# Final FFN output projection and final norm rebuilt token-major, with a transposed residual, lazily split activations and new slot roles

A Trainium2 kernel in Tile, reviewed for correctness before it was run.

## The reference

~~~python
import jax, jax.numpy as jnp
from jax import lax
import numpy as np
D_MODEL = 1024
BATCH = 1
SEQ = 512
DEPTH = 2
HEAD_DIM = 64
RET_HEADS = 8
DIL_HEADS = 8
SB_HEADS = D_MODEL // HEAD_DIM
RET_WIDTH = RET_HEADS * HEAD_DIM
DIL_WIDTH = DIL_HEADS * HEAD_DIM
SB_WIDTH = SB_HEADS * HEAD_DIM
HYB_IN = 4 * RET_WIDTH + 3 * DIL_WIDTH
D_FF = 2816
BLOCK = 128
RET_CHUNK = 128
RET_ROPE_THETA = 10000.0
ROPE_THETA = 500000.0
ROPE_DIM = HEAD_DIM // 4
DILATED_PATTERNS = ((128, 1), (512, 4), (2048, 16))
NORM_EPS = 1e-6
GN_EPS = 1e-5
N_EVEN = (DEPTH + 1) // 2
N_ODD = DEPTH // 2
kernel_name = "hybrid_retention_dilated_stickbreaking_macaron"
def rms_norm(x, g):
    xf = x.astype(jnp.float32)
    y = xf * lax.rsqrt(jnp.mean(xf * xf, axis=-1, keepdims=True) + NORM_EPS)
    return (y * g.astype(jnp.float32)).astype(x.dtype)
def swiglu_ffn(x, g, w_in, w_out):
    h = rms_norm(x, g)
    gate, up = jnp.split(h @ w_in, 2, axis=-1)
    return (jax.nn.silu(gate) * up) @ w_out
def split_heads(t, n_heads):
    b, s, _ = t.shape
    return t.reshape(b, s, n_heads, HEAD_DIM).transpose(0, 2, 1, 3)
def merge_heads(t):
    b, h, s, dh = t.shape
    return t.transpose(0, 2, 1, 3).reshape(b, s, h * dh)
def rotary(x, rot_dim, theta):
    s = x.shape[-2]
    half = rot_dim // 2
    inv_freq = 1.0 / (theta ** (jnp.arange(half, dtype=jnp.float32) / half))
    ang = jnp.arange(s, dtype=jnp.float32)[:, None] * inv_freq[None, :]
    cos, sin = jnp.cos(ang), jnp.sin(ang)
    xr = x[..., :rot_dim].astype(jnp.float32)
    x1, x2 = xr[..., :half], xr[..., half:]
    rot = jnp.concatenate([x1 * cos - x2 * sin, x2 * cos + x1 * sin], axis=-1).astype(x.dtype)
    return jnp.concatenate([rot, x[..., rot_dim:]], axis=-1)
def retention_chunkwise(q, k, v):
    b, h, s, dk = q.shape
    c = RET_CHUNK
    nc = s // c
    out_dtype = v.dtype
    q, k, v = (t.astype(jnp.float32) for t in (q, k, v))
    k = k * (dk ** -0.5)
    log_g = jnp.log(1.0 - 2.0 ** (-5.0 - jnp.arange(h, dtype=jnp.float32)))
    i = jnp.arange(c, dtype=jnp.float32)
    diff = i[:, None] - i[None, :]
    decay_in = jnp.where(diff >= 0, jnp.exp(jnp.maximum(diff, 0.0)[None] * log_g[:, None, None]), 0.0)
    qc = q.reshape(b, h, nc, c, dk)
    kc = k.reshape(b, h, nc, c, dk)
    vc = v.reshape(b, h, nc, c, -1)
    scores = jnp.einsum('bhnid,bhnjd->bhnij', qc, kc) * decay_in[None, :, None]
    inner = jnp.einsum('bhnij,bhnje->bhnie', scores, vc)
    k_decay = jnp.exp((c - 1 - i)[None, :] * log_g[:, None])
    kv = jnp.einsum('bhnjd,bhnje->nbhde', kc * k_decay[None, :, None, :, None], vc)
    chunk_decay = jnp.exp(c * log_g)[None, :, None, None]
    def step(state, kv_n):
        return state * chunk_decay + kv_n, state
    _, state_prev = lax.scan(step, jnp.zeros_like(kv[0]), kv)
    q_decay = jnp.exp((i + 1)[None, :] * log_g[:, None])
    cross = jnp.einsum('bhnid,nbhde->bhnie', qc * q_decay[None, :, None, :, None], state_prev)
    return (inner + cross).reshape(b, h, s, -1).astype(out_dtype)
def head_group_norm(o, g):
    of = o.astype(jnp.float32)
    mu = jnp.mean(of, axis=-1, keepdims=True)
    var = jnp.mean(jnp.square(of - mu), axis=-1, keepdims=True)
    y = (of - mu) * lax.rsqrt(var + GN_EPS)
    y = y * g.astype(jnp.float32).reshape(o.shape[1], 1, o.shape[3])
    return y.astype(o.dtype)
def band_attention(q, k, v, n_back):
    *lead, l_len, dh = q.shape
    nb = l_len // BLOCK
    qb = q.reshape(*lead, nb, BLOCK, dh)
    def with_prev(t):
        tb = t.reshape(*lead, nb, BLOCK, dh)
        prev = jnp.concatenate([jnp.zeros_like(tb[..., :1, :, :]), tb[..., :-1, :, :]], axis=-3)
        return jnp.concatenate([prev, tb], axis=-2)
    kb, vb = with_prev(k), with_prev(v)
    s = jnp.einsum('...nqd,...nkd->...nqk', qb, kb).astype(jnp.float32) * (dh ** -0.5)
    dist = (jnp.arange(BLOCK)[:, None] + BLOCK) - jnp.arange(2 * BLOCK)[None, :]
    in_band = (dist >= 0) & (dist <= n_back)
    key_pos = jnp.arange(nb)[:, None] * BLOCK - BLOCK + jnp.arange(2 * BLOCK)[None, :]
    mask = in_band[None] & (key_pos >= 0)[:, None, :]
    s = jnp.where(mask, s, -jnp.inf)
    m = jnp.max(s, axis=-1, keepdims=True)
    p = jnp.exp(s - m)
    den = jnp.sum(p, axis=-1, keepdims=True)
    o = jnp.einsum('...nqk,...nkd->...nqd', p, vb.astype(jnp.float32)) / den
    lse = (m + jnp.log(den))[..., 0]
    return o.reshape(*lead, l_len, dh), lse.reshape(*lead, l_len)
def dilated_attention(q, k, v):
    b, h, s, dh = q.shape
    outs, lses = [], []
    for window, dil in DILATED_PATTERNS:
        mult = dil * BLOCK
        s_pad = -(-s // mult) * mult
        pad = ((0, 0), (0, 0), (0, s_pad - s), (0, 0))
        def by_residue(t):
            return jnp.pad(t, pad).reshape(b, h, s_pad // dil, dil, dh).transpose(0, 1, 3, 2, 4)
        o, lse = band_attention(by_residue(q), by_residue(k), by_residue(v), window // dil)
        outs.append(o.transpose(0, 1, 3, 2, 4).reshape(b, h, s_pad, dh)[:, :, :s])
        lses.append(lse.transpose(0, 1, 3, 2).reshape(b, h, s_pad)[:, :, :s])
    w = jax.nn.softmax(jnp.stack(lses, axis=0), axis=0)
    o = jnp.sum(w[..., None] * jnp.stack(outs, axis=0), axis=0)
    return o.astype(q.dtype)
def stick_breaking_attention(q, k, v):
    b, h, s, dh = q.shape
    nb = s // BLOCK
    kf, vf = k.astype(jnp.float32), v.astype(jnp.float32)
    key_pos = jnp.arange(s)
    def one_block(args):
        q_blk, blk = args
        z = jnp.einsum('bhqd,bhkd->bhqk', q_blk.astype(jnp.float32), kf) * (dh ** -0.5)
        q_pos = blk * BLOCK + jnp.arange(BLOCK)
        causal = key_pos[None, :] < q_pos[:, None]
        log_stay = jnp.where(causal, jax.nn.log_sigmoid(-z), 0.0)
        later = lax.cumsum(log_stay, axis=3, reverse=True) - log_stay
        a = jnp.where(causal, jnp.exp(jax.nn.log_sigmoid(z) + later), 0.0)
        return jnp.einsum('bhqk,bhkd->bhqd', a, vf)
    q_blocks = q.reshape(b, h, nb, BLOCK, dh).transpose(2, 0, 1, 3, 4)
    o = lax.map(one_block, (q_blocks, jnp.arange(nb)))
    return o.transpose(1, 2, 0, 3, 4).reshape(b, h, s, dh).astype(q.dtype)
def retention_dilated_mixer(x, norm_g, w_in, ret_gn, w_out):
    h = rms_norm(x, norm_g)
    proj = h @ w_in
    cuts = [RET_WIDTH, 2 * RET_WIDTH, 3 * RET_WIDTH, 4 * RET_WIDTH,
            4 * RET_WIDTH + DIL_WIDTH, 4 * RET_WIDTH + 2 * DIL_WIDTH]
    rq, rk, rv, rg, dq, dk, dv = jnp.split(proj, cuts, axis=-1)
    rq = rotary(split_heads(rq, RET_HEADS), HEAD_DIM, RET_ROPE_THETA)
    rk = rotary(split_heads(rk, RET_HEADS), HEAD_DIM, RET_ROPE_THETA)
    ret = retention_chunkwise(rq, rk, split_heads(rv, RET_HEADS))
    ret = merge_heads(head_group_norm(ret, ret_gn)) * jax.nn.silu(rg)
    dq = rotary(split_heads(dq, DIL_HEADS), ROPE_DIM, ROPE_THETA)
    dk = rotary(split_heads(dk, DIL_HEADS), ROPE_DIM, ROPE_THETA)
    dil = merge_heads(dilated_attention(dq, dk, split_heads(dv, DIL_HEADS)))
    return jnp.concatenate([ret, dil], axis=-1) @ w_out
def stick_breaking_mixer(x, norm_g, w_in, w_out):
    h = rms_norm(x, norm_g)
    q, k, v = jnp.split(h @ w_in, 3, axis=-1)
    o = stick_breaking_attention(split_heads(q, SB_HEADS), split_heads(k, SB_HEADS), split_heads(v, SB_HEADS))
    return merge_heads(o) @ w_out
def setup_inputs(seed: int = 0) -> dict:
    key = jax.random.key(seed)
    ks = jax.random.split(key, 16)
    f32 = jnp.float32
    def gain(k, shape):
        return 1.0 + 0.02 * jax.random.normal(k, shape, f32)
    def dense(k, shape, fan_in):
        return jax.random.normal(k, shape, f32) * (fan_in ** -0.5)
    return {
        'x': jax.random.normal(ks[0], (BATCH, SEQ, D_MODEL), f32),
        'ffn1_norm': gain(ks[1], (DEPTH, D_MODEL)),
        'ffn1_w_in': dense(ks[2], (DEPTH, D_MODEL, 2 * D_FF), D_MODEL),
        'ffn1_w_out': dense(ks[3], (DEPTH, D_FF, D_MODEL), D_FF),
        'mix_norm': gain(ks[4], (DEPTH, D_MODEL)),
        'ffn2_norm': gain(ks[5], (DEPTH, D_MODEL)),
        'ffn2_w_in': dense(ks[6], (DEPTH, D_MODEL, 2 * D_FF), D_MODEL),
        'ffn2_w_out': dense(ks[7], (DEPTH, D_FF, D_MODEL), D_FF),
        'hyb_w_in': dense(ks[8], (N_EVEN, D_MODEL, HYB_IN), D_MODEL),
        'ret_gn': gain(ks[9], (N_EVEN, RET_WIDTH)),
        'hyb_w_out': dense(ks[10], (N_EVEN, RET_WIDTH + DIL_WIDTH, D_MODEL), RET_WIDTH + DIL_WIDTH),
        'sb_w_in': dense(ks[11], (N_ODD, D_MODEL, 3 * SB_WIDTH), D_MODEL),
        'sb_w_out': dense(ks[12], (N_ODD, SB_WIDTH, D_MODEL), SB_WIDTH),
        'final_norm': gain(ks[13], (D_MODEL,)),
    }
def reference(x, ffn1_norm, ffn1_w_in, ffn1_w_out, mix_norm, ffn2_norm, ffn2_w_in, ffn2_w_out,
              hyb_w_in, ret_gn, hyb_w_out, sb_w_in, sb_w_out, final_norm):
    for layer in range(DEPTH):
        x = x + 0.5 * swiglu_ffn(x, ffn1_norm[layer], ffn1_w_in[layer], ffn1_w_out[layer])
        if layer % 2 == 0:
            e = layer // 2
            x = x + retention_dilated_mixer(x, mix_norm[layer], hyb_w_in[e], ret_gn[e], hyb_w_out[e])
        else:
            o = layer // 2
            x = x + stick_breaking_mixer(x, mix_norm[layer], sb_w_in[o], sb_w_out[o])
        x = x + 0.5 * swiglu_ffn(x, ffn2_norm[layer], ffn2_w_in[layer], ffn2_w_out[layer])
    return rms_norm(x, final_norm)
_drawn_inputs = setup_inputs
def setup_inputs(seed=0):
    import zlib
    import numpy as np
    out = dict(_drawn_inputs(seed))
    spreads = {}
    factors = {'ffn1_norm': 4.032, 'ffn2_norm': 5.363, 'ret_gn': 25.967, 'final_norm': 7.548}
    for name, (base, spread) in spreads.items():
        noise = np.random.default_rng([zlib.crc32(name.encode()), seed]).standard_normal(out[name].shape)
        drawn = base * np.exp(spread * noise) if base else spread * noise
        out[name] = __import__('jax').numpy.asarray(drawn.astype(out[name].dtype))
    for name, factor in factors.items():
        out[name] = (out[name] * factor).astype(out[name].dtype)
    return out
~~~

## The kernel before

This version passed the check below.

Parts that the change does not touch are left out, as marked.

~~~python
from contextlib import ExitStack
import numpy as np
import concourse.bass as bass
import concourse.tile as tile
from concourse import mybir
from concourse._compat import with_exitstack
F32 = mybir.dt.float32
F32R = mybir.dt.float32r
AF = mybir.ActivationFunctionType
ALU = mybir.AluOpType
P = 128
SEQ = 512
D = 1024
DFF = 2816
KC = D // P
FC = DFF // P
NB = SEQ // P
DH = 64
NEG = -1.0e30
NORM_EPS = 1e-6
GN_EPS = 1e-5
DIRECT = (6, 4, 4, 6)
@with_exitstack
def trunk(ctx: ExitStack, tc: tile.TileContext, a: dict, out: bass.AP):
    nc = tc.nc
    cpool = ctx.enter_context(tc.tile_pool(name="cpool", bufs=1))
    dram = ctx.enter_context(tc.tile_pool(name="dram", bufs=1, space=bass.MemoryType.DRAM))
    hpool = ctx.enter_context(tc.tile_pool(name="hpool", bufs=1))
    big = ctx.enter_context(tc.tile_pool(name="big", bufs=1))
    tmp = ctx.enter_context(tc.tile_pool(name="tmp", bufs=1))
    psum = ctx.enter_context(tc.tile_pool(name="psum", bufs=1, space=bass.MemoryType.PSUM))
    NSLOT = 43
    WSLOTS = list(range(10))
    roles, turn_of = {}, {}
    def give(**kw):
        for k, v in kw.items():
            roles[k], turn_of[k] = list(v), 0
    give(wraw=WSLOTS[:4], whl=WSLOTS[4:])
    home = {"h": list(range(10, 18))}
    def oldest(role):
        n = turn_of[role] % len(roles[role])
        return roles[role][n:] + roles[role][:n]
    def others():
        return [i for i in range(10, NSLOT) if i not in home["h"]]
    TMPS = {"t": 5, "tp": 2, "r": 1, "r2": 1, "c2": 3, "st": 3, "oo": 2}
    BANK = {"acc": 3, "po": 1, "att": 4}
# ... lines 47 to 50 left out
    def T(shape=(P, SEQ), dt=F32, tag="t"):
        return tmp.tile(list(shape), dt, tag=tag, name=nm(tag), bufs=TMPS[tag])
    def B(shape, dt, tag):
        slot = roles[tag][turn_of[tag] % len(roles[tag])]
        turn_of[tag] += 1
        return big.tile(list(shape), dt, tag=f"m{slot}", name=nm(tag), bufs=1)
    def PS(tag):
        return psum.tile([P, SEQ], F32, tag=tag, name=nm(tag), bufs=BANK[tag])
    def ACC():
        return PS("acc")
    def ATT():
        return PS("att")
    def f32(ap):
        return ap.bitcast(F32)
    act = {"set": None, "load": None, "used": []}
    nosync = mybir.DependencyInfo(mybir.DependencyClass.NoSync, mybir.DependencyReason.DATA)
    def act_set(name):
# ... lines 68 to 70 left out
        for i in act["used"]:
            tc.add_manual_dep(ld.ins, i.name, nosync, reason="table set order")
        act.update(set=name, load=ld.ins, used=[])
    def func(o, i, f, **kw):
        r = nc.scalar.activation(out=o, in_=i, func=f, **kw)
        tc.add_manual_dep(r.ins, act["load"].name, nosync, reason="table set order")
        act["used"].append(r.ins)
        return r
    LNEXP = "natural_log_exp_and_others"
    SILU = "silu_and_others"
    order = {"on": False, "last": None}
    def ordered(r):
        if order["on"] and order["last"] is not None:
            tc.add_manual_dep(r.ins, order["last"].name, nosync, reason="order on TensorE")
        order["last"] = r.ins
        return r
    def mm(*args, **kw):
        return ordered(nc.tensor.matmul(*args, **kw))
    def tr(*args, **kw):
        return ordered(nc.tensor.transpose(*args, **kw))
    def const(name, cols, dt=F32):
        t = cpool.tile([P, cols], F32, tag=name, name=name)
        nc.sync.dma_start(t, a[name])
        return t
    def const_r(name, cols, tag=None):
        t = cpool.tile([P, cols], F32R, tag=tag or name, name=name)
# ... lines 97 to 100 left out
    eps_n = cpool.tile([P, 1], F32, tag="eps_n", name="eps_n")
    nc.vector.memset(eps_n, NORM_EPS)
    one = cpool.tile([P, 1], F32, tag="one", name="one")
    nc.vector.memset(one, 1.0)
    def weight(src, cols):
        raw = B((P, 1024), F32, "wraw")
        hi, lo = (B((P, 1024), F32R, "whl")[:, :cols] for _ in range(2))
# ... lines 108 to 117 left out
    def centre(key):
# ... lines 119 to 126 left out
        centred[key] = dram.tile([P, 1024], F32, tag=name, name=name)
        nc.sync.dma_start(centred[key], raw)
    def cut_ahead(key, cols):
        hi, lo = weight(array_unit(key), cols)
        keep = dram.tile([P, 2, cols], F32, tag="cut_" + "_".join(map(str, key)), name="cut_" + "_".join(map(str, key)))
# ... lines 132 to 152 left out
    def unit(key, cols):
        if key in cut:
            return weight_cut(key, cols)
        return weight(centred.get(key, array_unit(key)), cols)
    def mm3(ps, w, col, rhs_hi, rhs_lo, first, last):
        h, l = w
        mm(ps, h[:, col:col + P], rhs_hi, start=first, stop=False)
# ... lines 160 to 167 left out
    hh = [None] * KC
    def rstd(ps, eps, eps_t, tag="t", n=SEQ):
        act_set(LNEXP)
        l = T()[:, :n]
# ... lines 172 to 174 left out
        b = T()[:, :n]
        nc.vector.scalar_tensor_tensor(out=b, in0=ps, scalar=eps, in1=r0, op0=ALU.add, op1=ALU.mult)
        nc.vector.scalar_tensor_tensor(out=b, in0=b, scalar=-0.5, in1=r0, op0=ALU.mult, op1=ALU.mult)
        r = T(tag=tag)[:, :n]
        nc.vector.scalar_tensor_tensor(out=r, in0=b, scalar=1.5, in1=r0, op0=ALU.add, op1=ALU.mult)
        return r
    def norm_h(c, gcol):
        g = gains[:, gcol + c:gcol + c + 1]
        if c == 0:
            give(h=home["h"])
        hh[c] = B((P, 2, SEQ), F32R, "h")
        hi, lo = hh[c][:, 0, :], hh[c][:, 1, :]
        nc.scalar.activation(out=hi, in_=x[c], func=AF.Copy, scale=g)
        nc.vector.scalar_tensor_tensor(out=lo, in0=x[c], scalar=g, in1=f32(hi), op0=ALU.mult, op1=ALU.subtract)
    def norm_sum(c, ss, sl=slice(0, SEQ)):
        if c == 0:
            nc.scalar.activation(out=ss[:, sl], in_=x[c][:, sl], func=AF.Square)
        else:
            s = T()[:, sl]
            nc.scalar.activation(out=s, in_=x[c][:, sl], func=AF.Square)
            nc.vector.tensor_add(out=ss[:, sl], in0=ss[:, sl], in1=s)
    pending = []
    def norm_chunk(c, gcol, ss):
        norm_h(c, gcol)
        if c < KC - 4:
            norm_sum(c, ss)
        else:
            pending.append((c, ss))
    def rsqrt(b):
        r0 = T()
        func(r0, b, AF.Ln)
        func(r0, r0, AF.Exp, scale=-0.5)
        nc.vector.tensor_mul(out=b, in0=b, in1=r0)
        nc.vector.scalar_tensor_tensor(out=b, in0=b, scalar=-0.5, in1=r0, op0=ALU.mult, op1=ALU.mult)
        nc.vector.scalar_tensor_tensor(out=b, in0=b, scalar=1.5, in1=r0, op0=ALU.add, op1=ALU.mult)
        return b
    def norm_r(ss, epsr=None):
        with tc.high_priority(offset=2 * FIRST):
            while pending:
                norm_sum(*pending.pop(0))
        ps = PS("po")
        mm(ps, ones_ms, ss, start=True, stop=True)
        r = rstd(ps, NORM_EPS, eps_n, "r")
        if epsr is not None:
            nc.vector.tensor_scalar(out=epsr, in0=ps, scalar1=NORM_EPS, scalar2=GN_EPS, op0=ALU.add, op1=ALU.mult)
        return r
    def norm_start():
        return hpool.tile([P, SEQ], F32, tag="ss", name=nm("ss"))
    def proj_steps(src, ps, w=None):
        w = w or (unit(src, D) if isinstance(src, tuple) else weight(src, D))
        for k in range(KC):
            mm3(ps, w, k * P, hh[k][:, 0, :], hh[k][:, 1, :], k == 0, k == KC - 1)
            yield
    def proj_tile(*args):
        for _ in proj_steps(*args):
            pass
    PIECES = ((0, 8), (8, 7), (15, 7))
    def out_tile(src, ps, us, sl=slice(0, SEQ), then=None, soon=0):
        for p0, m in PIECES:
            with tc.high_priority(offset=soon):
                w = weight(src[:, p0 * P:(p0 + m) * P], m * P)
            for j in range(m):
                f = p0 + j
                mm3(ps[:, sl], w, j * P, us[f][:, 0, sl], us[f][:, 1, sl], f == 0, f == FC - 1)
            if then:
                then(p0)
    def add_half(d, ps, sl=slice(0, SEQ)):
        nc.vector.scalar_tensor_tensor(out=x[d][:, sl], in0=ps[:, sl], scalar=0.5, in1=x[d][:, sl],
                                       op0=ALU.mult, op1=ALU.add)
    def out_ffn(w_out, us, gcol, ahead, n):
        ss = norm_start()
        act_set(LNEXP)
        for d in range(KC):
            ps = ACC()
            m = n * (d + 1) // (KC - 1) - n * d // (KC - 1) if d < KC - 1 else 0
            out_tile(w_out[d], ps, us, then=lambda p: ahead.pop(0)() if p in (0, 8, 15)[3 - m:] else None,
                     soon=0 if d else 2 * FIRST)
            add_half(d, ps)
            norm_chunk(d, gcol, ss)
        return ss
    def out_last(w_out, us, gcol):
        ss = norm_start()
        act_set(LNEXP)
        for d in range(KC - 1):
            ps = ACC()
            out_tile(w_out[d], ps, us, soon=0 if d else 2 * FIRST)
            add_half(d, ps)
            norm_sum(d, ss)
            nc.scalar.activation(out=x[d], in_=x[d], func=AF.Copy, scale=gains[:, gcol + d:gcol + d + 1])
        hw = SEQ // 2
        halves = [slice(h * hw, h * hw + hw) for h in range(2)]
        pr = [PS("po") if h else ATT() for h in range(2)]
        def tile_half(h, then):
            ps, d = ACC(), KC - 1
            out_tile(w_out[d], ps, us, halves[h], then)
            add_half(d, ps, halves[h])
            q = T()[:, :hw]
            nc.scalar.activation(out=q, in_=x[d][:, halves[h]], func=AF.Square)
            nc.scalar.activation(out=x[d][:, halves[h]], in_=x[d][:, halves[h]], func=AF.Copy,
                                 scale=gains[:, gcol + d:gcol + d + 1])
            return q
        def mean(h, s, first):
            mm(pr[h][:, :hw], ones_ms, s, start=first, stop=not first)
        def finish(h, q):
            mean(h, q, False)
            r = rstd(pr[h][:, :hw], NORM_EPS, eps_n, "r", hw)
            for c in range(0, KC, 2):
                y = T(tag="tp" if c % 4 == 0 else "c2")
                for i in range(2):
                    nc.vector.tensor_mul(out=y[:, i * hw:i * hw + hw], in0=x[c + i][:, halves[h]], in1=r)
                nc.sync.dma_start(out[h, c // 2], y)
        q0 = tile_half(0, lambda p: None if p else mean(0, ss[:, halves[0]], True))
        def between(p):
            if not p:
                finish(0, q0)
                mean(1, ss[:, halves[1]], True)
        finish(1, tile_half(1, between))
    def out_first(wa, chunks):
        for d in range(KC):
            ps = ACC()
            w = unit((wa, d), 640)
            for f in range(5):
                mm3(ps, w, f * P, chunks[f][:, 0, :], chunks[f][:, 1, :], f == 0, f == 4)
                yield
            nc.vector.tensor_add(out=x[d], in0=ps, in1=x[d])
    def out_second(wb, chunks, gcol):
        ss = norm_start()
        for d0 in range(0, KC, 4):
            ws = [unit((wb, d0 // 2 + i), 768) for i in range(2)]
            ps = [ATT() for _ in range(4)]
            for f in ((0, 1), (2,)) if d0 == 0 else ((0, 1, 2),):
                for i in range(4):
                    for g in f:
                        mm3(ps[i], ws[i // 2], (i % 2) * 384 + g * P, chunks[5 + g][:, 0, :], chunks[5 + g][:, 1, :],
                            g == 0, g == 2)
            for i in range(4):
                with tc.high_priority(offset=2 * FIRST if d0 else 0):
                    nc.vector.tensor_add(out=x[d0 + i], in0=ps[i], in1=x[d0 + i])
                    norm_chunk(d0 + i, gcol, ss)
        return ss
    FIRST, BYDMA = 40, ()
    HT = SEQ // 2
    def normed_forms(rr, gcol, work, sums):
        give(tf=work, tt=sums)
        hn = []
        for g in range(2):
            t = [B((P, 2, SEQ), F32, "tf") for _ in range(2)]
            for kk in range(2):
                for i in range(2):
                    c = 4 * g + 2 * kk + i
                    nc.vector.scalar_tensor_tensor(out=t[kk][:, i, :], in0=x[c], scalar=gains[:, gcol + c:gcol + c + 1],
                                                   in1=rr, op0=ALU.mult, op1=ALU.mult)
            hn.append(t)
        b11, b12, b21, b22 = ([t[:, :, h * HT:h * HT + HT] for t in hn[g]] for g in range(2) for h in range(2))
        fm = {}
        def form(n, src):
            fm[n] = []
            for t in src:
                o = B((P, 2, 2, HT), F32R, "f" + n)
                split(o[:, 0], o[:, 1], t)
                fm[n].append(o)
        def less(a, b, sign=1.0):
            t = B((P, 2, 2, HT), F32, "tt")
            for kk in range(2):
                nc.vector.scalar_tensor_tensor(out=t[:, kk], in0=a[kk], scalar=sign, in1=b[kk],
                                               op0=ALU.mult, op1=ALU.subtract)
            return [t[:, kk] for kk in range(2)]
        t3 = less(b22, b12)
# ... lines 343 to 355 left out
        form("B21", b21)
        while True:
            yield fm
    def cut_raw(raw, src):
        hi, lo = (B((P, 2, SEQ), F32R, "whl") for _ in range(2))
        nc.scalar.copy(out=hi, in_=raw)
        nc.scalar.mul(out=lo, in_=f32(hi), mul=-1.0)
        nc.gpsimd.dma_start(lo, src, accum_op=ALU.add)
        return hi, lo
    def cut_form(src):
        hi, lo = (B((P, 2, SEQ), F32R, "whl") for _ in range(2))
        split(hi, lo, src)
        return hi, lo
    def product(bank, w, form, first):
        for p in range(2):
            o = bank[:, p * HT:p * HT + HT]
            for k in range(4):
                col = slice(k * P, k * P + P)
                h, l = (t[:, p, col] for t in w)
                bh, bl = form[k // 2][:, 0, k % 2, :], form[k // 2][:, 1, k % 2, :]
                mm(o, h, bh, start=first and p == 0 and k == 0, stop=False, skip_group_check=True)
                mm(o, h, bl, start=False, stop=False, skip_group_check=True)
                mm(o, l, bh, start=False, stop=k == 3, skip_group_check=True)
    def quad(wq, fm, uq, early, lazy):
        a21, a11, a22, a12 = (B((P, 2, SEQ), F32, "wraw") for _ in range(4))
        for t, i in ((a21, 2), (a11, 0), (a22, 3), (a12, 1)):
            nc.sync.dma_start(t, wq[i])
        p3 = B((P, 2, SEQ), F32, "p3")
        nc.vector.tensor_add(out=p3, in0=a11, in1=a21)
        if early and lazy:
            w22 = cut_raw(a22, wq[3])
        bc, bd_, ba, bb = (ATT() for _ in range(4))
        product(bc, cut_form(p3), next(fm)["T3"], True)
        s7 = T()
        nc.scalar.copy(out=s7, in_=bc)
        p1 = a21
        nc.vector.tensor_add(out=p1, in0=a21, in1=a22)
        product(bd_, cut_form(p1), next(fm)["T1"], True)
        w75 = T()
        nc.vector.tensor_add(out=w75, in0=bd_, in1=s7)
        w = (w22 if lazy else cut_form(a22)) if early else cut_raw(a22, wq[3])
        p2 = a22
        nc.vector.tensor_add(out=p2, in0=p1, in1=a11)
        product(bc, w, next(fm)["T4"], False)
        w = cut_form(a11) if early else cut_raw(a11, wq[0])
        p4 = a11
        nc.vector.tensor_add(out=p4, in0=p2, in1=a12)
        product(ba, w, next(fm)["B11"], True)
        u2 = T()
        nc.scalar.copy(out=u2, in_=ba)
        product(bb, cut_form(p2), next(fm)["T2"], True)
        nc.vector.tensor_add(out=u2, in0=bb, in1=u2)
        x21 = T(tag="tp")
        nc.vector.tensor_add(out=x21, in0=bc, in1=u2)
        x22 = w75
        nc.vector.tensor_add(out=x22, in0=u2, in1=w75)
        product(bd_, cut_form(p4), next(fm)["B22"], False)
        s2 = u2
        nc.vector.tensor_add(out=s2, in0=bd_, in1=u2)
        func(s2, s2, AF.Silu)
        def put(h, up, s):
            nc.vector.scalar_tensor_tensor(out=uq[:, :, h * HT:h * HT + HT], in0=up.rearrange("p (a t) -> p a t", a=2),
                                           scalar=-1.0, in1=s.rearrange("p (a t) -> p a t", a=2),
                                           op0=ALU.mult, op1=ALU.mult)
        put(1, x22, s2)
        product(ba, cut_raw(a12, wq[1]), next(fm)["B21"], False)
        s1 = T(tag="tp")
        func(s1, ba, AF.Silu)
        put(0, x21, s1)
    def ffn_seven(i, rms, gcol, first=None):
        order["on"] = True
        nd, wd, wq = DIRECT[i], a[f"wd{i}"], a[f"wq{i}"]
        lazy = nd == 4
        rest, old = others(), home["h"]
        forms, ext, late = rest[:14], rest[14:18], rest[18:]
        for i, n in enumerate(("T3", "T1", "T4", "B11", "T2", "B22", "B21")):
            give(**{"f" + n: forms[2 * i:2 * i + 2]})
        give(uq=late + old[:4])
        if lazy:
            give(wraw=oldest("wraw") + ext[:1], whl=oldest("whl") + ext[2:])
        uqs = []
        for f in range(nd):
            pg = ACC()
            if f == 0 and first:
                pu = ATT()
                for k in range(KC):
                    for w, ps in zip(first, (pg, pu)):
                        mm3(ps, w, k * P, hh[k][:, 0, :], hh[k][:, 1, :], k == 0, k == KC - 1)
            elif f == 0:
                with tc.high_priority(offset=FIRST):
                    w2 = [weight(wd[n], D) for n in (0, nd)]
                proj_tile(None, pg, w2[0])
            else:
                w2 = [(weight_dma if lazy and f >= 2 else weight)(wd[n], D) for n in (f, nd + f)]
                proj_tile(None, pg, w2[0])
            if f == 0 and first:
                rr = rms()
                act_set(SILU)
            elif f == 0:
                pu = ATT()
                for k, _ in enumerate(proj_steps(None, pu, w2[1])):
                    if k == 6:
                        rr = rms()
                        act_set(SILU)
            t1 = T(tag="tp")
            nc.vector.tensor_mul(out=t1, in0=pg, in1=rr)
            s = T()
            func(s, t1, AF.Silu)
            if f:
                pu = ATT()
                proj_tile(None, pu, w2[1])
            t2 = T(tag="tp")
            nc.vector.tensor_mul(out=t2, in0=pu, in1=rr)
            if f % 2 == 0:
                uqs.append(B((P, 2, SEQ), F32, "uq"))
            nc.vector.tensor_mul(out=uqs[-1][:, f % 2, :], in0=t2, in1=s)
        if lazy:
            fm = normed_forms(rr, gcol, late[nd // 2 + 1:], forms[12:] + forms[10:12])
            give(wraw=oldest("wraw") + old[6:], p3=ext[1:2], whl=oldest("whl") + old[4:6])
        else:
            fm = normed_forms(rr, gcol, ext, late[nd // 2:])
            for _ in range(7):
                next(fm)
            give(wraw=oldest("wraw") + ext[:3], p3=ext[3:], whl=oldest("whl") + old[4:])
        for q in range((FC - nd) // 2):
            uqs.append(B((P, 2, SEQ), F32, "uq"))
            quad(wq[q], fm, uqs[-1], q == 0, lazy)
        order["on"] = False
        ring, raws = oldest("whl"), oldest("wraw")
        give(u=forms + [i for i in raws + ring if i not in WSLOTS] + roles["p3"])
        us = []
        for f in range(FC):
            u = B((P, 2, SEQ), F32R, "u")
            split(u[:, 0, :], u[:, 1, :], uqs[f // 2][:, f % 2, :])
            us.append(u)
        give(wraw=[i for i in raws if i in WSLOTS], whl=[i for i in ring if i in WSLOTS])
        home["h"] = (late + old[:4])[:8]
        return us
    def mixer_roles():
        o = others()
        give(qk=o[:4], v=o[4:8], sp=o[8:11], ah=o[11:14], misc=o[14:15], qlo=o[15:17])
        give(**{f"o{i}": o[17 + i:18 + i] for i in range(8)})
        qlo[:] = [B((P, 2, SEQ), F32R, "qlo") for _ in range(2)]
        for l in qlo:
            nc.gpsimd.memset(f32(l[H1, :, :]), 0.0)
    def token_r(r):
        pt = ATT()
        for t in range(NB):
            tr(pt[:, t * P:(t + 1) * P], r[:, t * P:(t + 1) * P], ident)
        rtm = cpool.tile([P, NB], F32, tag="rtm", name=nm("rtm"))
        nc.vector.tensor_copy(rtm, pt.rearrange("p (b c) -> p b c", c=P)[:, :, 0])
        return rtm
    def values(wsrc, rtm, vs):
        w = []
        for g in range(2):
            pv = ACC()
            for k in range(KC):
                if g == 0 and k % 4 == 0:
                    w.append(unit((*wsrc, k // 4), 1024))
                kk = k % 4
                wh, wl = (p[:, kk * 256:kk * 256 + 256] for p in w[k // 4])
                for t in (2 * g, 2 * g + 1):
                    hi, lo = hh[k][:, 0, t * P:(t + 1) * P], hh[k][:, 1, t * P:(t + 1) * P]
                    o = pv[:, (t % 2) * 256:(t % 2) * 256 + 256]
                    mm(o, hi, wh, start=k == 0 and t % 2 == 0, stop=False, skip_group_check=True)
                    mm(o, hi, wl, start=False, stop=False, skip_group_check=True)
                    mm(o, lo, wh, start=False, stop=k == KC - 1, skip_group_check=True)
                yield
            vv = B((P, 2, 4, 2, DH), F32R, "v")
            for t in (2 * g, 2 * g + 1):
                v = vv[:, t % 2]
                src = pv[:, (t % 2) * 256:(t % 2) * 256 + 256].rearrange("p (h d) -> p h d", d=DH)
                rc = rtm[:, t:t + 1]
                nc.scalar.activation(out=v[:, :, 0, :], in_=src, func=AF.Copy, scale=rc)
                nc.vector.scalar_tensor_tensor(out=v[:, :, 1, :], in0=src, scalar=rc, in1=f32(v[:, :, 0, :]),
                                               op0=ALU.mult, op1=ALU.subtract)
                vs.append(v)
    BANKS = ("B0", "C0", "A0", "B1", "C1", "A1")
    PARTS = {"A0": [(0, 0, 0)], "A1": [(1, 0, 0)], "B0": [(0, 1, 0), (0, 3, 384)], "B1": [(1, 1, 0), (1, 3, 384)],
             "C0": [(0, 2, 0)], "C1": [(1, 2, 0)]}
    WIDTH = {b: 256 if b[0] == "C" else SEQ for b in BANKS}
    WHERE = {(e, j): (b, at) for b, ps in PARTS.items() for e, j, at in ps}
    def hl(b, tag):
        return T((P, 2, 256), F32R, "c2") if b[0] == "C" else B((P, 2, SEQ), F32R, tag)
    def size(j):
        return SEQ - j * P
    H0, H1 = slice(0, DH), slice(DH, P)
    HALF = (H0, H1)
    def cut_two(y, scale, tag):
        t = B((P, 2, SEQ), F32R, tag)
        nc.scalar.activation(out=t[:, 0, :], in_=y, func=AF.Copy, scale=scale)
        nc.vector.scalar_tensor_tensor(out=t[:, 1, :], in0=y, scalar=scale, in1=f32(t[:, 0, :]),
                                       op0=ALU.mult, op1=ALU.subtract)
        return t
    def move(to, rows, e, src):
        nc.sync.dma_start(f32(to[rows, e, :]), f32(src[HALF[e]]))
    def pack_k(y, tag):
        s = cut_two(y, 1.0, tag)
# ... lines 554 to 558 left out
    qlo = []
    turn = [0]
    def pack_q(y, tag, scale=1.0):
        s = cut_two(y, scale, tag)
        t = B((P, 2, SEQ), F32R, "qk")
        l = qlo[turn[0] % 2]
        turn[0] += 1
        for e in range(2):
            move(t, H0, e, s[:, 0, :])
            move(t, H1, e, s[:, 0, :])
            move(l, H0, e, s[:, 1, :])
        return t, l
    def scores(ps, q, k, e, parts, by_key, last=True):
        for i, part in enumerate(q):
            for n, (cs, qs, ks) in enumerate(parts):
                st, mv = (k[:, e, ks], part[:, e, qs]) if by_key else (part[:, e, qs], k[:, e, ks])
                mm(ps[:, cs], st, mv, start=i == 0 and n == 0, stop=last and i == 1, skip_group_check=True)
    def key_parts(b):
        return [(slice(at, at + size(j)), slice(j * P, SEQ), slice(j * P, j * P + P)) for _, j, at in PARTS[b]]
    def attend(v, p, e, banks, o, soon=0):
        po = PS("po")
        turns = [(0, 0), (3, 0), (0, 1), (3, 1), (1, 0), (1, 1), (2, 0), (2, 1)]
# ... lines 581 to 595 left out
    SOON = 60
# ... lines 597 to 622 left out
    class Flow:
        def __init__(self, steps):
            self.steps = steps
        def run(self, n):
            for _ in range(n):
                if next(self.steps, self) is self:
                    break
        def until(self, got, n):
            while len(got) < n:
                next(self.steps)
# ... lines 633 to 659 left out
    QPARTS = {"A0": [(0, 3, 0)], "A1": [(1, 3, 0)], "B0": [(0, 2, 0), (0, 0, 384)], "B1": [(1, 2, 0), (1, 0, 384)],
              "C0": [(0, 1, 0)], "C1": [(1, 1, 0)]}
    def dil_scores(e, q, k, dmask):
# ... lines 663 to 679 left out
        return rows
    def dil_turn(e, rows, tag):
        banks = {}
        for b in heads(e):
# ... lines 684 to 691 left out
    def hybrid(ss, gcol_next):
# ... lines 693 to 695 left out
        for p in range(4):
# ... lines 697 to 702 left out
            if p == 0:
                epsr = hpool.tile([P, SEQ], F32, tag="ss", name=nm("epsr"))
# ... lines 705 to 707 left out
            if p == 1:
                rtm = token_r(r)
                rtm2 = cpool.tile([P, NB], F32, tag="rtm2", name="rtm2")
# ... lines 711 to 834 left out
    def stick(ss, gcol_next):
# ... lines 836 to 851 left out
        def stream():
            yield from values(("sb_v", 0), rtm, vs[0])
            for i in range(1, 8):
                yield from plain_steps(("sb_q", i), r8, lambda y: pack_q(y, "misc"), q)
                yield from plain_steps(("sb_k", i), r, lambda y: pack_k(y, "misc"), k)
                if i in (2, 4, 6):
                    yield from values(("sb_v", i // 2), rtm, vs[i // 2])
            yield from out_first("sb_oa", outs)
        flow = Flow(stream())
        flow.run(19)
        z, o = None, None
        z = stick_scores(0, q[0], k[0])
        flow.run(10)
        for h in range(16):
# ... lines 866 to 872 left out
            flow.run(5)
            flow.until(vs[p // 2], NB)
            if e == 0:
                o = T(tag="oo")
# ... lines 877 to 882 left out
        ss = out_second("sb_ob", outs, gcol_next)
        order["on"] = False
        return ss
    x = [hpool.tile([P, SEQ], F32, tag=f"x{c}", name=f"x{c}") for c in range(KC)]
    zeros = T(dt=F32R)
    nc.vector.memset(f32(zeros), 0.0)
    idle = PS("po")
    for i in range(8):
        mm(idle, zeros[:, :P], zeros, start=i == 0, stop=i == 7)
    first = []
    for _ in range(2):
        first.append((B((P, 1024), F32, "wraw"), [B((P, 1024), F32R, "whl") for _ in range(2)]))
    for c in range(KC):
        (nc.sync if c else nc.scalar).dma_start(x[c], a["xT"][c])
        if c == 0:
            gains = const("gains", 60)
        if c % 2 == 0:
            for i, (raw, _) in enumerate(first):
                sl = slice(c * P, (c + 2) * P)
                nc.sync.dma_start(raw[:, sl], a["wd0"][i * DIRECT[0]][:, sl])
    for c in range(KC):
        for i, (raw, t) in enumerate(first):
            if c % 2 == 0:
                sl = slice(c * P, (c + 2) * P)
                (split if c or i else split_v)(t[0][:, sl], t[1][:, sl], raw[:, sl])
            if i == 0:
                norm_h(c, 0)
    first = [t for _, t in first]
    ones_ms = cpool.tile([P, P], F32, tag="ones_ms", name="ones_ms")
    ident = cpool.tile([P, P], F32, tag="ident", name="ident")
    def sums():
        nc.sync.dma_start(ones_ms, a["ones_ms"])
        nc.sync.dma_start(ident, a["ident"])
        ss = norm_start()
        for c in range(KC):
            norm_sum(c, ss)
        return norm_r(ss)
    sb = []
    for p in range(8):
        sb += [(("sb_q", p), D), (("sb_k", p), D)]
        if p % 2 == 0:
            sb += [(("sb_v", p // 2, u), D) for u in range(2)]
    sb += [(("sb_oa", d), 640) for d in range(8)] + [(("sb_ob", d), 768) for d in range(4)]
    ahead = [lambda u=u: cut_ahead(*u) for u in sb]
    ahead[4:4] = [lambda k=("hyb_rv", g, u): centre(k) for g in range(2) for u in range(2)]
    us = ffn_seven(0, sums, 0, first)
    ss = out_ffn(a["f1_out"][0], us, 8, ahead, 12)
    ss = hybrid(ss, 16)
    us = ffn_seven(1, lambda: norm_r(ss), 16)
    ss = out_ffn(a["f2_out"][0], us, 24, ahead, 13)
    us = ffn_seven(2, lambda: norm_r(ss), 24)
    ss = out_ffn(a["f1_out"][1], us, 32, ahead, 15)
    ss = stick(ss, 40)
    us = ffn_seven(3, lambda: norm_r(ss), 40)
    out_last(a["f2_out"][1], us, 48)
def _constants():
    f = np.float32
    i = np.arange(P)
    c = {}
    c["ones_ms"] = np.full((P, P), 1.0 / D, f)
    c["bd"] = ((i[:, None] // DH == i[None, :] // DH) / DH).astype(f)
    c["ident"] = np.eye(P, dtype=f)
    c["tri"] = np.where(i[:, None] >= i[None, :], f(-1), f(0)).astype(f)
    c["nones"] = np.full((P, P), -1, f)
    t = np.arange(SEQ, dtype=f)
    def angles(half, theta):
        inv = f(1.0) / (f(theta) ** (np.arange(half, dtype=f) / f(half)))
        return t[None, :] * inv[:, None].astype(f)
    ang = angles(32, 10000.0)
    cos, sin = np.cos(ang), np.sin(ang)
    rows_c, rows_s = np.zeros((P, SEQ), f), np.zeros((P, SEQ), f)
    for p in range(P):
        g, j = (p % DH) // 32, p % 32
        rows_c[p] = cos[g * 16 + j % 16]
        rows_s[p] = sin[g * 16 + j % 16] * (-1 if j < 16 else 1)
    lg = np.log1p(-(2.0 ** (-5.0 - np.arange(8))))
    for n, sign, scale in (("rot_q", 1, 1.0), ("rot_k", -1, DH ** -0.5)):
        dec = scale * np.exp(sign * lg[:, None] * np.arange(SEQ)[None, :])
        dec = np.repeat(dec.reshape(4, 2, SEQ), DH, 1)
        c[n] = np.concatenate([rows_c * dec, rows_s * dec], 2).astype(f)
    ang = angles(8, 500000.0)
# ... lines 964 to 969 left out
            rows_s[p] = sin[j % 8] * (-1 if j < 8 else 1)
    c["rot_dil"] = np.concatenate([rows_c, rows_s], 1)
    dist = i[:, None] + (SEQ - P) - np.arange(SEQ)[None, :]
    mult = ((dist <= 128).astype(int) + (dist % 4 == 0) * (dist <= 512) + (dist % 16 == 0) * (dist <= 2048)) * (dist >= 0)
    c["dmask"] = np.where(mult > 0, -np.log(np.maximum(mult, 1)), -NEG).astype(f)
    return {k: np.ascontiguousarray(v, dtype=f) for k, v in c.items()}
def _layout(i):
    def g(n):
        return np.asarray(i[n])
    def cols(w):
        n = w.shape[-1] // P
        return np.ascontiguousarray(w.reshape(KC, P, n, P).transpose(2, 1, 0, 3).reshape(n, P, D))
    def rows(w):
        n = w.shape[0] // P
        return np.ascontiguousarray(w.reshape(n, P, KC, P).transpose(2, 1, 0, 3).reshape(KC, P, n * P))
    def vals(w):
        n = w.shape[1] // 256
        return np.ascontiguousarray(w.reshape(2, 4, P, n, 256).transpose(3, 0, 2, 1, 4).reshape(n, 2, P, 1024))
    o = {"xT": np.ascontiguousarray(g("x")[0].T.reshape(KC, P, SEQ))}
    for n, s in (("f1", "ffn1"), ("f2", "ffn2")):
        w = g(s + "_w_out")
        o[n + "_out"] = np.stack([rows(w[l]) for l in range(2)])
    for n in range(4):
        c = cols(g(("ffn1", "ffn2")[n % 2] + "_w_in")[n // 2])
        nd = DIRECT[n]
        nq = (FC - nd) // 2
        o[f"wd{n}"] = np.concatenate([c[:nd], c[FC:FC + nd]])
        c = c.reshape(2, FC, P, 2, 512)[:, nd:].reshape(2, nq, 2, P, 2, 512)
        o[f"wq{n}"] = np.ascontiguousarray(c.transpose(1, 0, 4, 3, 2, 5).reshape(nq, 4, P, 2, 512))
    w = g("hyb_w_in")[0]
    e = np.arange(DH)
    half = np.where(e % 32 < 16, (e // 32) * 16 + e % 32, 32 + (e // 32) * 16 + e % 32 - 16)
    perm = (np.arange(8)[:, None] * DH + half[None, :]).reshape(-1)
    o["hyb_rq"] = cols(w[:, :512][:, perm])
    o["hyb_rk"] = cols(w[:, 512:1024][:, perm])
    o["hyb_rv"] = vals(w[:, 1024:1536])
    o["hyb_g"] = cols(w[:, 1536:2048])
    o["hyb_dq"] = cols(w[:, 2048:2560])
    o["hyb_dk"] = cols(w[:, 2560:3072])
    o["hyb_dv"] = vals(w[:, 3072:3584])
    def rows2(w):
        v = w.reshape(8, P, KC, P)
        ra = v[:5].transpose(2, 1, 0, 3).reshape(KC, P, 640)
        rb = v[5:].reshape(3, P, 4, 2, P).transpose(2, 1, 3, 0, 4).reshape(4, P, 768)
        return np.ascontiguousarray(ra), np.ascontiguousarray(rb)
    o["hyb_oa"], o["hyb_ob"] = rows2(g("hyb_w_out")[0])
    w = g("sb_w_in")[0]
    o["sb_q"] = cols(w[:, :1024])
    o["sb_k"] = cols(w[:, 1024:2048])
    o["sb_v"] = vals(w[:, 2048:])
    o["sb_oa"], o["sb_ob"] = rows2(g("sb_w_out")[0])
    def gc(v):
        return v.reshape(-1, P).T
    f1, mx, f2 = g("ffn1_norm"), g("mix_norm"), g("ffn2_norm")
    parts = []
    for l in range(2):
        parts += [gc(f1[l]), gc(mx[l]), gc(f2[l])]
    parts += [gc(g("final_norm")), gc(g("ret_gn")[0])]
    o["gains"] = np.ascontiguousarray(np.concatenate(parts, 1))
    return o
def kernel(**inputs):
    import concourse.bacc as _bacc
    from concourse.bass_utils import run_bass_kernel_spmd as _run
    arrays = {**_layout(inputs), **_constants()}
    nc = _bacc.Bacc("TRN2", target_bir_lowering=False, num_devices=1, dynamic_dma_scratch_size=2048)
    args = {
        n: nc.dram_tensor(n, v.shape, mybir.dt.from_np(v.dtype), kind="ExternalInput").ap()
        for n, v in arrays.items()
    }
    out = nc.dram_tensor("outT", (2, KC // 2, P, SEQ), F32, kind="ExternalOutput").ap()
    with tile.TileContext(nc) as tc:
        trunk(tc, args, out)
    r = _run(nc, [arrays], core_ids=[0])
    got = r.results[0]["outT"].reshape(2, KC // 2, P, 2, SEQ // 2)
    return np.ascontiguousarray(got.transpose(0, 4, 1, 3, 2).reshape(1, SEQ, D))
~~~

## The change

The last FFN's output projection now produces tokens on partitions and features along the free axis, so the final RMS norm becomes a per-partition scalar taken from an accumulated square. All eight PSUM banks hold the four token tiles by two feature halves while the 22 weight rows stream through. The last four rows are held back and applied tile by tile, so that the norm and store of one tile overlap the matmuls of the next. The residual is turned with 32x32 block transposes and a DRAM round trip, and the split of the hidden activations is spread over the first weight rows.

~~~diff
--- before.py
+++ after.py
@@ -251,45 +251,74 @@
                      soon=0 if d else 2 * FIRST)
             add_half(d, ps)
             norm_chunk(d, gcol, ss)
         return ss
-    def out_last(w_out, us, gcol):
-        ss = norm_start()
+    REST = 4
+    def out_last(w_out, us, gain):
         act_set(LNEXP)
-        for d in range(KC - 1):
-            ps = ACC()
-            out_tile(w_out[d], ps, us, soon=0 if d else 2 * FIRST)
-            add_half(d, ps)
-            norm_sum(d, ss)
-            nc.scalar.activation(out=x[d], in_=x[d], func=AF.Copy, scale=gains[:, gcol + d:gcol + d + 1])
-        hw = SEQ // 2
-        halves = [slice(h * hw, h * hw + hw) for h in range(2)]
-        pr = [PS("po") if h else ATT() for h in range(2)]
-        def tile_half(h, then):
-            ps, d = ACC(), KC - 1
-            out_tile(w_out[d], ps, us, halves[h], then)
-            add_half(d, ps, halves[h])
-            q = T()[:, :hw]
-            nc.scalar.activation(out=q, in_=x[d][:, halves[h]], func=AF.Square)
-            nc.scalar.activation(out=x[d][:, halves[h]], in_=x[d][:, halves[h]], func=AF.Copy,
-                                 scale=gains[:, gcol + d:gcol + d + 1])
-            return q
-        def mean(h, s, first):
-            mm(pr[h][:, :hw], ones_ms, s, start=first, stop=not first)
-        def finish(h, q):
-            mean(h, q, False)
-            r = rstd(pr[h][:, :hw], NORM_EPS, eps_n, "r", hw)
-            for c in range(0, KC, 2):
-                y = T(tag="tp" if c % 4 == 0 else "c2")
-                for i in range(2):
-                    nc.vector.tensor_mul(out=y[:, i * hw:i * hw + hw], in0=x[c + i][:, halves[h]], in1=r)
-                nc.sync.dma_start(out[h, c // 2], y)
-        q0 = tile_half(0, lambda p: None if p else mean(0, ss[:, halves[0]], True))
-        def between(p):
-            if not p:
-                finish(0, q0)
-                mean(1, ss[:, halves[1]], True)
-        finish(1, tile_half(1, between))
+        order["on"] = True
+        order["last"] = None
+        give(turned=home["h"][:4], xt=home["h"][4:])
+        keep = dram.tile([KC, P, SEQ], F32, tag="turned", name="turned")
+        xt, got, sums, ws = [], [], [(t, n) for t in range(NB) for n in range(2)], []
+        def turn(c):
+            t = B((P, 2, SEQ), F32, "turned")
+            for i in range(2):
+                nc.vector.transpose(out=t[:, i, :], in_=x[c + i])
+            nc.sync.dma_start(keep[c:c + 2].rearrange("c p t -> p c t"), t)
+        def fetch(t):
+            xt.append(B((P, D), F32, "xt"))
+            for j in range(4):
+                at = t * P + j * 32
+                nc.sync.dma_start(xt[t][j * 32:j * 32 + 32].rearrange("p (c j) -> p c j", j=32),
+                                  keep.rearrange("c (b p) t -> p (c b) t", p=32)[:, :, at:at + 32])
+        def products(f, t, n):
+            for i, (u, w) in enumerate(((0, 0), (0, 1), (1, 0))):
+                mm(got[2 * t + n], us[f][:, u, t * P:t * P + P], ws[f][w][:, n * SEQ:n * SEQ + SEQ],
+                   start=f == 0 and i == 0, stop=f == FC - 1 and i == 2)
+        made = us[0]
+        us = []
+        for f in range(FC):
+            while made and len(us) < 3 * f + 3:
+                us.append(made.pop(0)())
+            if f == FC - REST - 1:
+                give(whl=oldest("whl") + home["h"][:2])
+                g = B((P, D), F32, "turned")
+                nc.sync.dma_start(g, gain)
+            with tc.high_priority(offset=2 * FIRST if f < 2 else 0):
+                ws.append(weight(w_out[f], D))
+            if 8 <= f < 12:
+                turn(2 * (f - 8))
+            elif 12 <= f < 12 + NB:
+                fetch(f - 12)
+            if f < FC - REST:
+                for t, n in sums:
+                    if f == 0:
+                        got.append(PS("acc" if len(got) < 3 else "po" if len(got) == 3 else "att"))
+                    products(f, t, n)
+        for t in range(NB):
+            st = T((P, 8), tag="st")
+            ys = []
+            for n in range(2):
+                for f in range(FC - REST, FC):
+                    products(f, t, n)
+                z = xt[t][:, n * SEQ:n * SEQ + SEQ]
+                nc.vector.scalar_tensor_tensor(out=z, in0=got[2 * t + n], scalar=0.5, in1=z, op0=ALU.mult, op1=ALU.add)
+                nc.scalar.activation(out=T(tag="tp"), in_=z, func=AF.Square, accum_out=st[:, n:n + 1])
+                ys.append(T())
+                nc.vector.tensor_mul(out=ys[n], in0=z, in1=g[:, n * SEQ:n * SEQ + SEQ])
+            ms, l, r, b = (st[:, i:i + 1] for i in range(2, 6))
+            nc.vector.tensor_add(out=ms, in0=st[:, 0:1], in1=st[:, 1:2])
+            func(l, ms, AF.Ln, bias=eps_n, scale=1.0 / D)
+            func(r, l, AF.Exp, scale=-0.5)
+            nc.vector.tensor_scalar(out=ms, in0=ms, scalar1=1.0 / D, scalar2=NORM_EPS, op0=ALU.mult, op1=ALU.add)
+            nc.vector.tensor_mul(out=b, in0=ms, in1=r)
+            nc.vector.scalar_tensor_tensor(out=b, in0=b, scalar=-0.5, in1=r, op0=ALU.mult, op1=ALU.mult)
+            nc.vector.scalar_tensor_tensor(out=b, in0=b, scalar=1.5, in1=r, op0=ALU.add, op1=ALU.mult)
+            nc.vector.tensor_scalar_mul(ys[1], ys[1], b)
+            nc.sync.dma_start(out[t, :, SEQ:], ys[1])
+            nc.scalar.activation(out=ys[0], in_=ys[0], func=AF.Copy, scale=b)
+            nc.scalar.dma_start(out[t, :, :SEQ], ys[0])
     def out_first(wa, chunks):
         for d in range(KC):
             ps = ACC()
             w = unit((wa, d), 640)
@@ -421,9 +450,9 @@
         product(ba, cut_raw(a12, wq[1]), next(fm)["B21"], False)
         s1 = T(tag="tp")
         func(s1, ba, AF.Silu)
         put(0, x21, s1)
-    def ffn_seven(i, rms, gcol, first=None):
+    def ffn_seven(i, rms, gcol, first=None, last=False):
         order["on"] = True
         nd, wd, wq = DIRECT[i], a[f"wd{i}"], a[f"wq{i}"]
         lazy = nd == 4
         rest, old = others(), home["h"]
@@ -482,13 +511,13 @@
             quad(wq[q], fm, uqs[-1], q == 0, lazy)
         order["on"] = False
         ring, raws = oldest("whl"), oldest("wraw")
         give(u=forms + [i for i in raws + ring if i not in WSLOTS] + roles["p3"])
-        us = []
-        for f in range(FC):
+        def made(f):
             u = B((P, 2, SEQ), F32R, "u")
             split(u[:, 0, :], u[:, 1, :], uqs[f // 2][:, f % 2, :])
-            us.append(u)
+            return u
+        us = [[lambda f=f: made(f) for f in range(FC)]] if last else [made(f) for f in range(FC)]
         give(wraw=[i for i in raws if i in WSLOTS], whl=[i for i in ring if i in WSLOTS])
         home["h"] = (late + old[:4])[:8]
         return us
     def mixer_roles():
@@ -932,10 +961,10 @@
     ss = out_ffn(a["f2_out"][0], us, 24, ahead, 13)
     us = ffn_seven(2, lambda: norm_r(ss), 24)
     ss = out_ffn(a["f1_out"][1], us, 32, ahead, 15)
     ss = stick(ss, 40)
-    us = ffn_seven(3, lambda: norm_r(ss), 40)
-    out_last(a["f2_out"][1], us, 48)
+    us = ffn_seven(3, lambda: norm_r(ss), 40, last=True)
+    out_last(a["last_out"], us, a["last_gain"])
 def _constants():
     f = np.float32
     i = np.arange(P)
     c = {}
@@ -987,9 +1016,11 @@
         return np.ascontiguousarray(w.reshape(2, 4, P, n, 256).transpose(3, 0, 2, 1, 4).reshape(n, 2, P, 1024))
     o = {"xT": np.ascontiguousarray(g("x")[0].T.reshape(KC, P, SEQ))}
     for n, s in (("f1", "ffn1"), ("f2", "ffn2")):
         w = g(s + "_w_out")
-        o[n + "_out"] = np.stack([rows(w[l]) for l in range(2)])
+        o[n + "_out"] = np.stack([rows(w[l]) for l in range(2)][:2 if n == "f1" else 1])
+    o["last_out"] = np.ascontiguousarray(w[1].reshape(FC, P, D))
+    o["last_gain"] = np.tile(g("final_norm").reshape(1, D), (P, 1))
     for n in range(4):
         c = cols(g(("ffn1", "ffn2")[n % 2] + "_w_in")[n // 2])
         nd = DIRECT[n]
         nq = (FC - nd) // 2
@@ -1035,10 +1066,9 @@
     args = {
         n: nc.dram_tensor(n, v.shape, mybir.dt.from_np(v.dtype), kind="ExternalInput").ap()
         for n, v in arrays.items()
     }
-    out = nc.dram_tensor("outT", (2, KC // 2, P, SEQ), F32, kind="ExternalOutput").ap()
+    out = nc.dram_tensor("outT", (NB, P, D), F32, kind="ExternalOutput").ap()
     with tile.TileContext(nc) as tc:
         trunk(tc, args, out)
     r = _run(nc, [arrays], core_ids=[0])
-    got = r.results[0]["outT"].reshape(2, KC // 2, P, 2, SEQ // 2)
-    return np.ascontiguousarray(got.transpose(0, 4, 1, 3, 2).reshape(1, SEQ, D))
+    return np.ascontiguousarray(r.results[0]["outT"].reshape(1, SEQ, D))
~~~

## The check

The check is the build for the chip, then a run in the instruction-level simulator with its race detector on. The run must end, and the outputs must be finite and agree with the reference within bounds. The ways it can end:

A. it passes
B. a data race: two accesses to the same memory (SBUF, PSUM or DRAM) that nothing orders, a PSUM bank conflict among them
C. a semaphore race: a wait that different increments can meet, or an increment or clear that is not ordered with a wait and can change what the wait sees
D. deadlock or hang: instructions wait on each other for ever, whether the build finds the cycle, the simulator stops, or the run times out
E. NaN or inf turns up in an output or on the way
F. wrong values: finite, but they differ from the reference by more than the check allows
G. a read of memory that was never written or still holds another tile's data, or an access out of bounds
H. the build refuses the kernel: no space, an operand or instruction that the hardware rules do not allow, or a check of the builder such as low-precision accumulation
I. the chip stops the program with an error

## The review, before the run

**PSUM.** `got` takes 3 "acc", 1 "po" and 4 "att" tiles, which is exactly `BANK`. Each (t, n) sum has its own bank, starts at `f == 0 and i == 0` and stops at f = 21, i = 2. No two groups share a bank, and `ordered` keeps the matmuls in code order. Safe.

**Layout.** `lhsT` is `us[f]` over 128 tokens and `rhs` is a [128, 512] slice of weight row f, so the result is token by feature. `last_out` is `w[1].reshape(FC, P, D)`, with `w` left over from the ffn2 pass. The block transpose puts `x[c][b*32+q, at+p]` at `keep[c, b*32+p, at+q]`. `fetch` reads it back to partition `j*32+p`, column `(c*4+b)*32+q`, which is the right feature. The output shape (NB, P, D) matches the host reshape.

**Norm.** ms/D + eps, Ln/Exp and one Newton step follow the same form as `rstd`. The two halves' sums go to columns 0 and 1 of `st`, and the remaining values use columns 2 to 5. `st` has 3 buffers, "t" has 5 and "tp" has 2, all released within or shortly after a trip. Safe.

**Lazy split.** `len(us) < 3 * f + 3` finishes all 22 by f = 7. The first `turn` comes at f = 8, so the `uq` slots reused by `turned` and `xt` have had their last read in code order. The u role is 14 + 7 + 1 = 22 slots, one per tile.

**Slots of the big pool.** This place deserves the least trust. Every `m{slot}` tag has `bufs=1`, and a slot named by two roles is serialised by lifetime.

Let h = `home["h"]`, eight slots. `turned` is h[0..3] and `xt` is h[4..7]. The four `turn` calls at f = 8..11 take indices 0..3 of `turned`, leaving its counter at 4.

At f = 17, `give(whl=oldest("whl") + home["h"][:2])` makes the weight ring six old slots followed by h[0] and h[1]. The next line is `g = B((P, D), F32, "turned")`. Its index is 4 % 4 = 0, so `g` also lives in h[0].

The ring's counter restarts at 0 and each `weight` takes two entries:
- Row 17 takes entries 0 and 1.
- Row 18 takes entries 2 and 3.
- Row 19 takes entries 4 and 5.
- Row 20 takes entries 6 and 7, so its hi part is h[0] and its lo part is h[1].
- Row 21 wraps to entries 0 and 1, free once row 17's products are done.

The count of eight live entries is right for four held-back rows. The slot choice is not.

The gain DMA writes `g` in h[0] first in code order, at f = 17. The hi part of row 20 can be written only after `g` is released, that is after its last reader. All readers are `nc.vector.tensor_mul(out=ys[n], in0=z, in1=g[...])` in the closing loop, for t = 0..3.

Each of those needs `z`, which needs `got[2 * t + n]` complete. That needs `products(20, t, n)`, whose first matmul reads `ws[20][0]`, the hi part of row 20.

The cycle is: row 20 hi waits for the release of `g`; that release waits for the multiplies; the multiplies wait for products of row 20; those products wait for row 20 hi. Tile orders by data and lifetime, so it will not overwrite `g`, and no priority opens the cycle. It should be found as the kernel is scheduled.

The lo part in h[1] is harmless, since that `turned` tile is finished after its store to `keep`. Giving the ring h[1] and h[2] instead would remove the overlap.

**Earlier refusals.** The new tiles have the 4 KiB-per-partition size of the existing slots. The operands are ordinary F32R matmuls, Vector transposes of whole 32x32 blocks, and DMAs with partitions in dim 0. Nothing there looks likely to be refused first.

Chances: A 4%, B 1%, C 1%, D 88%, E 0%, F 2%, G 2%, H 2%, I 0%.

Forecast: D

## The result

The version deadlocked.

~~~text
DeadlockException: Deadlock detected!
Tile whl_2923_18774 (needed by I-18777, InstTensorCopy from kernel.py::163) is waiting for a slot of tag 'm30' of pool 'big' (bufs=1); all of that tag's slots are held by turned_2912_18729.
If the tiles on a line above must be live at the same time, raise bufs= for their tag or give some of them another tag.
  line 1071, in kernel: with tile.TileContext(nc) as tc:
~~~

## The repair

A later version passed the same check. Against the failing version:

~~~diff
--- before.py
+++ after.py
@@ -275,19 +275,19 @@
             for i, (u, w) in enumerate(((0, 0), (0, 1), (1, 0))):
                 mm(got[2 * t + n], us[f][:, u, t * P:t * P + P], ws[f][w][:, n * SEQ:n * SEQ + SEQ],
                    start=f == 0 and i == 0, stop=f == FC - 1 and i == 2)
         made = us[0]
         us = []
         for f in range(FC):
             while made and len(us) < 3 * f + 3:
                 us.append(made.pop(0)())
             if f == FC - REST - 1:
-                give(whl=oldest("whl") + home["h"][:2])
+                give(whl=oldest("whl") + home["h"][1:3])
                 g = B((P, D), F32, "turned")
                 nc.sync.dma_start(g, gain)
             with tc.high_priority(offset=2 * FIRST if f < 2 else 0):
                 ws.append(weight(w_out[f], D))
             if 8 <= f < 12:
                 turn(2 * (f - 8))
             elif 12 <= f < 12 + NB:
                 fetch(f - 12)
             if f < FC - REST:
~~~

## Why

**The fault.** Two lines next to each other in `out_last` give one slot to two lifetimes that overlap in code order. At f = 17 the line `give(whl=oldest("whl") + home["h"][:2])` adds h[0] and h[1] to the weight ring, where h is `home["h"]`. The next line, `g = B((P, D), F32, "turned")`, takes its slot from a role made of h[0..3]. The four `turn` calls at f = 8..11 have already advanced that role's counter to 4. Since 4 % 4 = 0, `g` gets h[0] as well. `B` gives every slot tag `bufs=1`.

**The slot number.** Running `home["h"]` through the printed `ffn_seven` calls gives these values:
- Call 0 (old home 10..17) leaves 36..42 and 10.
- Call 1 leaves 29..36.
- Call 2 leaves 28, 37..42 and 29.
- Call 3 has `late` = 30..36, so it leaves 30..36 and 28.

So h[0] is slot 30, which is the `m30` of the message. This assumes that the omitted mixer lines leave `home` alone, and the match agrees with that.

**Code order.** The holder comes first. `nc.sync.dma_start(g, gain)` writes `g` at f = 17. After the `give`, the ring has eight entries and its counter is 0. Rows 17, 18, 19 and 20 take entries 0–1, 2–3, 4–5 and 6–7. The hi part of row 20 therefore asks for entry 6, which is h[0], later in the code than `g`. The readers of `g` come later still: `nc.vector.tensor_mul(out=ys[n], in0=z, in1=g[...])` in the closing loop.

The tile names fit this. Each `weight` call names one `wraw` and two `whl` tiles. From `turned_2912`, row 17 uses 2913–2915, row 18 uses 2916–2918 and row 19 uses 2919–2921. Row 20 uses 2922 for its raw tile and 2923 for its hi part, and the message names `whl_2923`. The count supposes one counter in `nm` and no other names drawn in between. The bodies of `nm` and part of `weight` are omitted.

**The cycle.**
- Row 20's hi part waits for `g` to be released.
- `g` is released only after the closing multiplies.
- Each multiply reads `z`, which needs `got[2 * t + n]` complete.
- That needs `products(20, t, n)`, because each bank sums all 22 rows and its group stops at row 21; `REST = 4` puts the products of rows 18–21 in the closing loop.
- Those products read row 20's hi part.

With `g` first in the slot, no ordering satisfies this, so scheduling ends with "all of that tag's slots are held by turned_2912_18729".

**The repair.** Only one line changes: `home["h"][:2]` becomes `home["h"][1:3]`. The ring's extra entries are now h[1] and h[2], slots 31 and 32. They last held the `turned` tiles of `turn(2)` and `turn(4)`, whose only reader is the store to `keep` at f = 9 and f = 10. Neither waits on any held-back row. Slot 30 stays with `g` until the end.

This is a cure. The two lifetimes no longer share a slot, and the ring still has the eight entries that four held-back rows need. The repaired version passed the same check, so the transposes, the DRAM round trip, the bank allocation and the per-token norm needed no change to pass.

**Not settled.** Raising `bufs` for the tag, as the message suggests, was not run. It would need space that the evidence does not show to be free.

## On a chip

The build stopped while Tile was scheduling, so this version produced no program for a chip to run. If the same waits were emitted they could never be met, and the Trainium skill's "Debugging Trainium Hangs" lists an unsatisfiable set of dependencies as a cause of hangs; that case was not run.

## The review in hindsight

The review was right, and the deciding step was "Its index is 4 % 4 = 0, so `g` also lives in h[0]". It counted the `turned` role's turns to the new allocation and then counted the ring's entries row by row until entry 6 met the same slot.

It then put the three events in code order: the write of `g`, the request for row 20's hi part, and the late reads of `g`. It followed the dependency of those reads back through `z`, `got` and the held-back products. That showed a closed cycle where there might have been only a delay.

It separated the harmless overlap in h[1] from the fatal one in h[0], and its proposed h[1] and h[2] is the repair that passed. The message names the tile and holder it described. No real flaw stands out.

## What to carry to other kernels

When a change lends slots from one role to another, write out the slot that each later allocation gets, including the wrap of the role's own counter. For each slot shared by two roles, ask whether the first tile's last reader depends on the second tile. If it does, and the slot has one buffer, the build deadlocks; if the first tile finishes without the second, this sharing does not close that cycle. Look hardest where work is held back to a closing loop, because an operand written before that loop and read in it stays live across the allocations in between.
